# A change to a kernel

A Trainium2 kernel in Tile. Each change is traced through the code before it is run; then its result is given, and at the end why.

## The inputs

From the reference program:

~~~python
D_MODEL = 1024
BATCH = 1
SEQ = 1024
DEPTH = 2
GRID_W = 64
CTX_LEN = 256
N_MOD = 6
EPS = 1e-6
MLA_HEADS = 8
MLA_NOPE = 64
MLA_ROPE = 32
MLA_V = 64
MLA_Q_LORA = 256
MLA_KV_LORA = 128
ROPE_BASE = 10000.0
Q_BLOCK = 128
CONV_CH = 256
CONV_K = 31
HY_CH = 256
HY_ORDER = 2
HY_SHORT_K = 3
HY_EMB = 33
HY_BANDS = 16
HY_HID = 64
HY_DECAY_SLOW = 3.07
HY_DECAY_FAST = 15.35
MLA_OUT = MLA_HEADS * MLA_V
MIX_WIDTH = MLA_OUT + CONV_CH + HY_CH
OFF_KV = MLA_Q_LORA
OFF_CONV = OFF_KV + MLA_KV_LORA + MLA_ROPE
OFF_HY = OFF_CONV + 2 * CONV_CH
IN_COLS = OFF_HY + (HY_ORDER + 1) * HY_CH
N_EXPERTS = 16
EXPERT_FF = 1024
CAPACITY_FACTOR = 2
kernel_name = 'hybrid_mla_conformer_hyena_ec_block'
~~~

The reference program's inputs, by name, type and shape:

~~~text
x: float32 [1, 1024, 1024]
c: float32 [1, 1024]
ctx: float32 [1, 256, 1024]
c_ctx: float32 [1024]
mod_w: float32 [2, 1024, 6144]
mod_b: float32 [2, 6144]
norm1_g: float32 [2, 1024]
w_in: float32 [2, 1024, 1696]
q_a_g: float32 [2, 256]
w_q_b: float32 [2, 256, 768]
kv_a_g: float32 [2, 128]
w_kv_b: float32 [2, 128, 1024]
conv_dw_w: float32 [2, 31, 256]
conv_dw_b: float32 [2, 256]
conv_ln_g: float32 [2, 256]
conv_ln_b: float32 [2, 256]
hy_short_w: float32 [2, 3, 768]
hy_short_b: float32 [2, 768]
hy_w1: float32 [2, 33, 64]
hy_b1: float32 [2, 64]
hy_w2: float32 [2, 64, 64]
hy_b2: float32 [2, 64]
hy_w3: float32 [2, 64, 1024]
hy_sin_freq: float32 [2, 2, 64]
hy_decay: float32 [2, 256]
hy_skip: float32 [2, 2, 256]
group_norm_g: float32 [2, 1024]
w_out: float32 [2, 1024, 1024]
norm2_g: float32 [2, 1024]
router_w: float32 [2, 1024, 16]
w_gate: float32 [2, 16, 1024, 1024]
w_up: float32 [2, 16, 1024, 1024]
w_down: float32 [2, 16, 1024, 1024]
final_norm_g: float32 [1024]
~~~

## The kernel

This version passes the check below. Parts that the changes do not touch are left out, as marked.

~~~python
import math
from contextlib import ExitStack
import numpy as np
import concourse.bass as bass
import concourse.tile as tile
from concourse import bacc as _bacc
from concourse import mybir
from concourse.bass_utils import run_bass_kernel_spmd as _run
from concourse.masks import make_identity
F32 = mybir.dt.float32
F32R = mybir.dt.float32r
U32 = mybir.dt.uint32
AF = mybir.ActivationFunctionType
ALU = mybir.AluOpType
AX = mybir.AxisListType
EPS = 1e-6
ATT_SCALE = 96.0 ** -0.5
NPT = 16
HY0, HYN = 0, 5
PADW = 15 + 1024 + 15 + 256 + 15
def _bc(ap, n):
    return bass.AP(tensor=ap.tensor, offset=ap.offset, ap=[[0, n]] + [list(x) for x in ap.ap])
class Kernel:
    def __init__(self, nc, tc, A, out, es, dbg=None):
        self.nc, self.tc, self.A, self.out, self.dbg = nc, tc, A, out, dbg or {}
        self.T, self.S, self.V, self.G = nc.tensor, nc.scalar, nc.vector, nc.gpsimd
        self.pp = None
        self.dp = es.enter_context(tc.tile_pool(name="dram", bufs=1, space=bass.MemoryType.DRAM))
        self.cp = es.enter_context(tc.tile_pool(name="const", bufs=1))
        self.n = 0
    def pool(self, es, name, bufs=2):
        return es.enter_context(self.tc.tile_pool(name=name, bufs=bufs, reuse_waits="tile"))
    def banks(self, es, **tags):
        assert sum(tags.values()) <= 8
        self.n += 1
        pool = es.enter_context(self.tc.tile_pool(name=f"psum{self.n}", bufs=1, space=bass.MemoryType.PSUM, reuse_waits="tile"))
        def ps(tag, shape=(128, 512)):
            self.n += 1
            return pool.tile(list(shape), F32, name=f"{tag}{self.n}", tag=tag, bufs=tags[tag])
        return ps
    def t(self, pool, shape, dt, tag, bufs=None):
        self.n += 1
        return pool.tile(list(shape), dt, name=f"{tag}_{self.n}", tag=tag, bufs=bufs)
    def dump(self, name, ap):
        if name in self.dbg:
            self.nc.sync.dma_start(self.dbg[name], ap)
    def hilo(self, hi, lo, src, eng=None):
        self.S.activation(hi, src, AF.Copy)
        (eng or self.V).tensor_tensor(lo, src, hi.bitcast(F32), ALU.subtract)
    def mm3(self, out, ah, al, bh, bl, first, last):
        mm = self.T.matmul
        mm(out, ah, bh, start=first, stop=False, skip_group_check=True)
        mm(out, ah, bl, start=False, stop=False, skip_group_check=True)
        mm(out, al, bh, start=False, stop=last, skip_group_check=True)
    def mm(self, out, a, b, first=True, last=True):
        self.T.matmul(out, a, b, start=first, stop=last, skip_group_check=True)
    def rsqrt(self, out, ss):
        n = out.shape[-1]
        self.G.tensor_scalar(out, ss, EPS, None, ALU.add)
        self.G.tensor_tensor(out, out, self.mhalf[: out.shape[0], :n], ALU.pow)
# ... lines 61 to 79 left out
        self.gd = [self.t(d, [8, 2, 128, 3, 256], F32, f"gd{l}") for l in range(2)]
# ... lines 81 to 86 left out
        nc, A, V = self.nc, self.A, self.V
# ... lines 88 to 114 left out
    def sin(self, P, out, x, n):
        V = self.V
        k = self.t(P, [64, n], F32, "sk")
        MAGIC = 12582912.0
# ... lines 119 to 128 left out
    def filter_taps(self, l, F, P, ps):
        nc, A, S, V, G = self.nc, self.A, self.S, self.V, self.G
# ... lines 131 to 151 left out
        wk = (w1, w2)
        chunks = [(c, min(512, npos - c)) for c in range(0, npos, 512)]
        for k in range(2):
            K = 33 if k == 0 else 64
# ... lines 156 to 192 left out
    def spectra(self, F, P, ps, jobs, lo_t, nk, units, mats, er_, n, nrm_i):
        nc, A, S, V, G = self.nc, self.A, self.S, self.V, self.G
        J = []
# ... lines 196 to 214 left out
        for nm, s_, op in (("pe", "p", ALU.add), ("po", "p", ALU.subtract), ("qo", "q", ALU.subtract), ("qe", "q", ALU.add)):
# ... lines 216 to 231 left out
            for un, ex, m, kind, unit in units:
                if un != nm:
                    continue
                W = self.t(P, [128, 2, nk, 128], F32R, "fw", bufs=2)
# ... lines 236 to 251 left out
    def filters(self):
        A = self.A
        with ExitStack() as es:
            M = self.pool(es, "mod", 2)
            F = self.pool(es, "taps", 1)
# ... lines 257 to 261 left out
            with ExitStack() as es2:
                P = self.pool(es2, "mlp", 1)
# ... lines 264 to 271 left out
            P = self.pool(es, "spectra", 2)
# ... lines 273 to 284 left out
    def win(self, l, M):
        nc, A, S, V, G = self.nc, self.A, self.S, self.V, self.G
        last = l == 1
        with ExitStack() as es:
            H = self.pool(es, f"hT{l}", 1)
# ... lines 290 to 294 left out
            with ExitStack() as es2:
                P = self.pool(es2, f"qkv{l}", 2)
# ... lines 297 to 307 left out
                for g0, g1 in ((0, 4), (4, 8), (8, 10)):
                    ctx = g0 == 8
                    N = 128 * (g1 - g0)
                    xs = []
                    for i in range(g0, g1):
                        x = self.t(P, [128, 1024], F32, "xin", bufs=4)
                        if l == 0:
                            src = A["x"][128 * i:128 * i + 128] if not ctx else A["ctx"][128 * (i - 8):128 * (i - 8) + 128]
                        else:
                            src = self.xd[0][128 * i:128 * i + 128]
                        nc.sync.dma_start(x, src)
                        junk = self.t(P, [128, 1024], F32, "junk", bufs=1)
                        st = self.t(P, [128, 1], F32, "st", bufs=4)
# ... lines 321 to 323 left out
                        V.tensor_scalar(x, x, r, None, ALU.mult)
                        xs.append(x)
                    a, b = (2, 3) if ctx else (0, 1)
                    for k in range(8):
                        p = ps("t")
                        for i, x in enumerate(xs):
                            self.T.transpose(p[:, 128 * i:128 * i + 128], x.rearrange("p (f k) -> p k f", k=8)[:, k, :], self.ident)
                        sl = slice(128 * g0, 128 * g0 + N)
# ... lines 332 to 334 left out
                        V.tensor_tensor(hl[:, k, sl], v[:, :N], hh[:, k, sl].bitcast(F32), ALU.subtract)
                    noq = ctx and last
                    c0 = 256 if noq else 0
                    tq = [None if noq and f < 2 else ps("q") for f in range(4)]
                    for i in range(g0, g1):
                        p = ps("mm")
                        for k in range(8):
                            self.mm3(p[:, c0:448], hh[:, k, 128 * i:128 * i + 128], hl[:, k, 128 * i:128 * i + 128],
                                     wh[:, k, c0:448], wl[:, k, c0:448], k == 0, k == 7)
                        st = self.t(P, [128, 2], F32, "st2", bufs=4)
                        r = self.t(P, [128, 2], F32, "rst2", bufs=4)
# ... lines 346 to 351 left out
                        if not noq:
                            S.activation(u[:, 0:256], p[:, 0:256], AF.Copy, scale=r[:, 0:1])
                        S.activation(u[:, 256:384], p[:, 256:384], AF.Copy, scale=r[:, 1:2])
                        if ctx:
                            V.tensor_copy(u[:, 384:416], p[:, 384:416])
# ... lines 357 to 361 left out
                        for f in range(4):
                            if tq[f] is None:
                                continue
                            w = 128 if f < 3 else 32
                            self.T.transpose(tq[f][0:w, 128 * j:128 * j + 128], u[:, 128 * f:128 * f + w], self.ident)
                    for f in range(3):
                        if tq[f] is None:
                            continue
                        dh, dl = (M["qh"][:, f, sl], M["ql"][:, f, sl]) if f < 2 else (M["kvh"][:, sl], M["kvl"][:, sl])
                        S.activation(dh, tq[f][:, :N], AF.Copy, scale=gq[:, f:f + 1])
                        V.scalar_tensor_tensor(dl, tq[f][:, :N], gq[:, f:f + 1], dh.bitcast(F32), ALU.mult, ALU.subtract)
                    S.activation(M["kr"][64:96, sl], tq[3][0:32, :N], AF.Copy)
                    V.tensor_tensor(M["kr"][96:128, sl], tq[3][0:32, :N], M["kr"][64:96, sl].bitcast(F32), ALU.subtract)
            with ExitStack() as es2:
                P = self.pool(es2, f"wfm{l}", 2)
                ps = self.banks(es2, mm=8)
                nc.scalar.dma_start(M["tab"], A["k_tab"])
                sc = self.t(P, [128, 6, 4], F32, "scols", bufs=1)
                nc.sync.dma_start(sc, A["hy_short"][l])
                pad = M["pad"]
                V.memset(pad, 0.0)
                chunks = [(0, 512), (512, 512)] + ([] if last else [(1024, 256)])
                th = None
                for m in range(10):
                    wr = self.t(P, [128, 8, 128], F32, "wfr")
                    nc.sync.dma_start(wr, A["w_fm"][l][m])
                    wh = self.t(P, [128, 8, 128], F32R, "wfh")
                    wl = self.t(P, [128, 8, 128], F32R, "wfl")
                    self.hilo(wh, wl, wr)
                    pss = []
                    for c, N in chunks:
                        p = ps("mm")
                        for k in range(8):
                            self.mm3(p[:, :N], wh[:, k, :], wl[:, k, :], hh[:, k, c:c + N], hl[:, k, c:c + N], k == 0, k == 7)
                        pss.append(p)
                    if m in (0, 2):
                        th = self.t(P, [128, 1280], F32, "th")
# ... lines 399 to 404 left out
                    else:
# ... lines 406 to 415 left out
                        V.scalar_tensor_tensor(b, pss[1][:, 0:1], sc[:, h, 2:3], b, ALU.mult, ALU.add)
                        n = 1024 if last else 1280
                        nc.sync.dma_start(self.zd[l][h][:, :n], z[:, :n])
                nc.sync.dma_start(M["cw"], A["conv_cols"][l])
# ... lines 420 to 422 left out
    def taps(self, l, M, P):
        S, V, G = self.S, self.V, self.G
        n = 1024 if l == 1 else 1024 + 15 + 256
        pad, w, w2 = M["pad"], M["cw"], M["cw2"]
        for k in range(31):
            for ct in range(2):
                a, x = M["cacc"][:, ct, :n], pad[:, ct, k:k + n]
                if k == 0:
                    S.activation(a, x, AF.Identity, bias=w[:, ct, 31:32], scale=w2[:, ct, 0:1])
                elif ct == 1 and k < NPT:
                    t = self.t(P, [128, 1295], F32, "tap", bufs=2)[:, :n]
                    S.activation(t, x, AF.Copy, scale=w2[:, ct, k:k + 1])
                    G.tensor_tensor(a, a, t, ALU.add)
                else:
                    V.scalar_tensor_tensor(a, x, w2[:, ct, k:k + 1], a, ALU.mult, ALU.add)
    def conv(self, l, M, P, ps):
        nc, S, V = self.nc, self.S, self.V
        acc, w2 = M["cacc"], M["cw2"]
        for i in range(10 if l == 0 else 8):
            o = 128 * i if i < 8 else 1039 + 128 * (i - 8)
            p = ps("ha")
            for ct in range(2):
                self.T.transpose(p[:, 128 * ct:128 * ct + 128], acc[:, ct, o:o + 128], self.ident)
            bs = self.t(P, [128, 6], F32, "bs", bufs=2)
            mv = self.t(P, [128, 2], F32, "mv", bufs=2)
            r = self.t(P, [128, 1], F32, "cr", bufs=2)
            V.bn_stats(bs, p[:, 0:256])
            V.bn_aggr(mv, bs)
            self.rsqrt(r, mv[:, 1:2])
            xh = self.t(P, [128, 2, 256], F32, "m1y")[:, 0]
            V.tensor_scalar(xh, p[:, 0:256], mv[:, 0:1], r, ALU.subtract, ALU.mult)
            pb = ps("hx", (128, 2, 128))
            zz = self.t(P, [128, 3, 256], F32, "gt", bufs=2)[:, 0:1].rearrange("p a (b c) -> p (a b) c", b=2)
            for ct in range(2):
                self.T.transpose(pb[:, ct, :], xh[:, 128 * ct:128 * ct + 128], self.ident)
            for ct in range(2):
                S.activation(zz[:, ct, :], pb[:, ct, :], AF.Identity, bias=w2[:, ct, 33:34], scale=w2[:, ct, 32:33])
            th = self.t(P, [128, 2, 256], F32, "m2y")[:, 0].rearrange("p (b c) -> p b c", b=2)
            S.activation(th, zz, AF.Tanh)
            V.scalar_tensor_tensor(zz, th, 1.0, zz, ALU.add, ALU.mult)
            nc.sync.dma_start(self.yd[l][2][0:2, :, 128 * i:128 * i + 128].rearrange("c p t -> p c t"), zz)
    def mla(self, l, M):
        nc, A, S, V, G = self.nc, self.A, self.S, self.V, self.G
        last = l == 1
        with ExitStack() as es:
            P = self.pool(es, f"mla{l}", 2)
            H = self.pool(es, f"hy{l}", 1)
            ps = self.banks(es, s=2, o=1, p=2, hx=1, ha=2)
            tab = M["tab"]
            def operand(nm, n):
                return tuple(self.t(P, [128, n], F32R, f"{nm}{x}", bufs=1) for x in "hl")
            Q3 = {0: operand("Q0", 1024)}
            K2 = [operand("K0", 1280)]
            Q3[2] = operand("Q2", 1024)
            C2 = [] if last else [operand(f"QC{i}", 256) for i in range(2)]
            K2.append(operand("K1", 1280))
            Q3[1] = operand("Q1", 1024)
            def fixed(K, Qs):
                if K:
                    S.activation(K[0][64:96, :], M["kr"][64:96, :].bitcast(F32), AF.Copy)
                    S.activation(K[1][64:96, :], M["kr"][96:128, :].bitcast(F32), AF.Copy)
                    G.memset(K[0][96:128, :].bitcast(F32), 1.0)
                    G.memset(K[1][96:128, :].bitcast(F32), 0.0)
                for Q in Qs:
                    for x in Q:
                        G.memset(x[96:128, :].bitcast(F32), 0.0)
            def values(i):
                wr, wh, wl = (self.t(P, [128, 512], dt, "pt", bufs=6)[:, :256] for dt in (F32, F32R, F32R))
                nc.scalar.dma_start(wr, A["w_v"][l][:, 256 * i:256 * i + 256])
                self.hilo(wh, wl, wr)
                for k in range(10):
                    p = ps("p")[:, :256]
                    s = slice(128 * k, 128 * k + 128)
                    self.mm3(p, M["kvh"][:, s], M["kvl"][:, s], wh, wl, True, True)
                    v = Vt[k] = self.t(P, [128, 256], F32, f"Vt{k}", bufs=1)
                    S.activation(v, p, AF.Copy)
            Vt = [None] * 10
            def queries(h):
                self.queries(P, ps, l, h, M, Q3[h % 3], C2[h % 2] if C2 else None, tab)
            def keys(h):
                self.keys(P, ps, l, h, M, K2[h % 2], Q3[h % 3], C2[h % 2] if C2 else None)
            queries(0)
            fixed(K2[0], [Q3[0]] + C2[:1])
            keys(0)
            fixed(K2[1], [Q3[1]] + C2[1:])
            values(0)
            queries(1)
            keys(1)
            fixed(None, [Q3[2]])
            hy = None
            for h in range(8):
                if h == 4:
                    values(1)
                if h % 2 == 0 and not last:
                    self.attend(P, ps, l, [(h + j, K2[j], C2[j], 0, 256, 1024) for j in range(2)], Vt, range(8, 10))
                if h < 6:
                    queries(h + 2)
                self.attend(P, ps, l, [(h, K2[h % 2], Q3[h % 3], c, 512, c) for c in (0, 512)], Vt, range(10))
                if h < 6:
                    keys(h + 2)
                if h == 0:
                    self.conv(l, M, H, ps)
                if h >= HY0:
                    if hy is None:
                        hy = self.hyena(l, M, H, ps)
                    for _ in range(100 if h == 7 else HYN):
                        if next(hy, 1) == 1:
                            break
    def queries(self, P, ps, l, h, M, Q, QC, tab):
        nc, A, S, V, G = self.nc, self.A, self.S, self.V, self.G
        wr = self.t(M["pool"], [128, 2, 128], F32, "wq")
        nc.scalar.dma_start(wr, A["w_q"][l][h])
        wh = self.t(P, [128, 2, 128], F32R, "wqh", bufs=1)
        wl = self.t(P, [128, 2, 128], F32R, "wql", bufs=1)
        self.hilo(wh, wl, wr)
        for c, N in ((0, 512), (512, 512), (1024, 256))[: 3 if QC else 2]:
            p = ps("p")
            s = slice(c, c + N)
            for k in range(2):
                self.mm3(p[:, :N], wh[:, k, :], wl[:, k, :], M["qh"][:, k, s], M["ql"][:, k, s], k == 0, k == 1)
            if c < 1024:
                tq = self.t(P, [96, 512], F32, "tq", bufs=1)
                t2 = self.t(P, [96, 512], F32, "tq2", bufs=1)
                V.tensor_tensor(tq, p[0:96, :], tab[0:96, s], ALU.mult)
                V.tensor_tensor(t2[64:96, :], p[96:128, :], tab[96:128, s], ALU.mult)
                G.tensor_tensor(tq[64:96, :], tq[64:96, :], t2[64:96, :], ALU.add)
                self.hilo(Q[0][0:96, s], Q[1][0:96, s], tq)
            else:
                self.hilo(QC[0][0:96, :], QC[1][0:96, :], p[0:96, :N])
    def keys(self, P, ps, l, h, M, K, Q, QC):
        nc, A = self.nc, self.A
        wr = self.t(M["pool"], [128, 64], F32, "wk")
        nc.scalar.dma_start(wr, A["w_k"][l][h])
        wh = self.t(P, [128, 64], F32R, "wkh")
        wl = self.t(P, [128, 64], F32R, "wkl")
        self.hilo(wh, wl, wr)
        for c, N in ((0, 512), (512, 512), (1024, 256)):
            p = ps("p")
            s = slice(c, c + N)
            self.mm3(p[0:64, :N], wh, wl, M["kvh"][:, s], M["kvl"][:, s], True, True)
            self.hilo(K[0][0:64, s], K[1][0:64, s], p[0:64, :N])
        self.largest(P, ps, K, Q, 1024, 0, 1280, h == 0)
        if QC:
            self.largest(P, ps, K, QC, 256, 1024, 256, h == 0)
    def largest(self, P, ps, K, Q, nq, k0, nk, first):
        V = self.V
        qt = nq // 128
        kch = [(c, min(512, k0 + nk - c)) for c in range(k0, k0 + nk, 512)]
        mx = self.t(P, [128, 8, 3], F32, "mx")
        for n, (c, N) in enumerate(kch):
            for q in range(qt):
                p = ps("s" if first else "p")
                self.mm(p[:, :N], Q[0][0:96, 128 * q:128 * q + 128], K[0][0:96, c:c + N])
                V.tensor_reduce(mx[:, q, n:n + 1], p[:, :N], AX.X, ALU.max)
        m1 = self.t(P, [128, 8], F32, "m1")
        V.tensor_reduce(m1[:, :qt], mx[:, :qt, :len(kch)], AX.X, ALU.max)
        V.tensor_scalar(m1[:, :qt], m1[:, :qt], -1.0, None, ALU.mult)
        for c in range(0, nq, 512):
            N = min(512, nq - c)
            p = ps("p")
            for q in range(c // 128, (c + N) // 128):
                self.T.transpose(p[0:1, 128 * q - c:128 * q - c + 128], m1[:, q:q + 1], self.ident)
            self.S.activation(Q[0][96:97, c:c + N], p[0:1, :N], AF.Copy)
    def attend(self, P, ps, l, lanes, Vt, kts):
        nc, A, S, V, G = self.nc, self.A, self.S, self.V, self.G
        N = lanes[0][4]
        tail = lanes[0][0] == lanes[1][0] == 7
        oacc = ps("o")
        sums = [[], []]
        def add(eng, a, b):
            sm = self.t(P, [128, 512], F32, "psum", bufs=4)
            eng.tensor_tensor(sm[:, :N], a[:, :N], b[:, :N], ALU.add)
            return sm
        for n, kt in enumerate(kts):
            pts = []
            s = slice(128 * kt, 128 * kt + 128)
            for hd, K, Q, c, _, _ in lanes:
                p = ps("s")
                self.mm3(p[:, :N], K[0][:, s], K[1][:, s], Q[0][:, c:c + N], Q[1][:, c:c + N], True, True)
                pt = self.t(P, [128, 512], F32, "pt", bufs=6)
                S.activation(pt[:, :N], p[:, :N], AF.Exp, scale=ATT_SCALE)
                pts.append(pt)
            for i, pt in enumerate(pts):
                hd = lanes[i][0]
                self.mm(oacc[64 * i:64 * i + 64, :N], Vt[kt][:, 64 * (hd % 4):64 * (hd % 4) + 64], pt[:, :N], n == 0, kt == kts[-1])
            if n % 2 == 0:
                prev = pts
                continue
            for i in range(2):
                sm = add(V if tail and n > 8 else G, prev[i], pts[i])
                if n > 1:
                    sm = add(V if tail and n > 8 else G, sums[i], sm)
                sums[i] = sm
        den = ps("p")
        for i in range(2):
            self.mm(den[64 * i:64 * i + 64, :N], self.ones, sums[i][:, :N])
        rd = self.t(P, [128, 512], F32, "rd", bufs=1)
        V.reciprocal(rd[:, :N], den[:, :N])
        o = rd
        V.tensor_tensor(o[:, :N], oacc[:, :N], rd[:, :N], ALU.mult)
        for i, (hd, _, _, _, _, at) in enumerate(lanes):
            r = 64 * (hd % 2)
            (nc.scalar if tail else nc.sync).dma_start(self.yd[l][hd // 6][hd // 2 % 3][r:r + 64, at:at + N], o[64 * i:64 * i + 64, :N])
    def hyena(self, l, M, P, ps):
        nc, A, S, V, G = self.nc, self.A, self.S, self.V, self.G
        last = l == 1
        n = 1024 if last else 1280
        MP = M["pool"]
        v = self.t(MP, [128, 2, 1295], F32, "cacc")
        G.dma_start(v[:, :, :n], self.zd[l][0:2, :, :n].rearrange("h p t -> p h t"))
        fe = self.t(MP, [128, 1280], F32, "kr")[:, :1024].rearrange("p (c t) -> p c t", c=2)
        pad = self.t(MP, [128, 2, PADW], F32, "pad").rearrange("p a b -> p (a b)")
        EO = pad[:, 0:2048].rearrange("p (c s t) -> p c s t", c=2, s=2)
        cx = pad[:, 2048:2048 + 512].rearrange("p (s c t) -> p s c t", s=2, c=2)
        def table(src):
            t = self.t(P, [128, 2, 512], F32R, "ht", bufs=6)[:, :, :src.shape[2] * src.shape[3]].rearrange("p h (k m) -> p h k m", k=src.shape[2])
            G.dma_start(t, src)
            return t[:, 0], t[:, 1]
        def split(T, p, sl):
            self.hilo(T[(slice(None), 0) + sl], T[(slice(None), 1) + sl], p)
        def product(px, gt, u, w):
            x = px.rearrange("p (s c) -> p s c", s=2)
            m1 = self.t(P, [128, 2, 256], F32, "m1y", bufs=1)[:, :, :w]
            m2 = self.t(P, [128, 2, 256], F32, "m2y", bufs=1)[:, :, :w]
            re = gt[:, 0:3:2, :] if u == 0 else gt[:, 0:1, :].to_broadcast([128, 2, w])
            V.tensor_tensor(m1, x, re, ALU.mult)
            V.tensor_tensor(m2, x[:, ::-1, :], gt[:, 1:2, :].to_broadcast([128, 2, w]), ALU.mult)
            G.tensor_tensor(m1[:, 0], m1[:, 0], m2[:, 0], ALU.add)
            G.tensor_tensor(m1[:, 1], m1[:, 1], m2[:, 1], ALU.subtract)
            yh = self.t(P, [128, 2, 256], F32R, "yh", bufs=1)[:, :, :w]
            yl = self.t(P, [128, 2, 256], F32R, "yl", bufs=1)[:, :, :w]
            self.hilo(yh, yl, m1)
            return yh, yl
        def load_g(u, gd, o, c=slice(0, 256)):
            w = 3 if u == 0 else 2
            g = self.t(P, [128, 3, 256], F32, "gt", bufs=2)[:, :, c]
            G.dma_start(g[:, 0:w, :], gd[u, o, :, 0:w, c])
            return g
        for o in range(2):
            for ct in range(2):
                V.tensor_tensor(fe[:, ct], v[:, ct, 511::-1], v[:, ct, 512:1024], ALU.add)
                V.tensor_tensor(v[:, ct, 0:512], v[:, ct, 0:512], v[:, ct, 1023:511:-1], ALU.subtract)
            for blk, (fw, ci, si) in enumerate(((("C2", "S2"), "C2i", "S2i"), (("C4", "C4"), "C4", "C4"))):
                T = self.t(P, [128, 2, 2, 2, 256], F32R, "hT", bufs=2)
                D = {}
                for nm in fw + (ci, si):
                    if nm not in D:
# ... lines 670 to 685 left out
                pe, oe = ps("ha"), ps("ha")
                for j in range(2):
                    u = 2 * blk + j
                    g = load_g(u, self.gd[l], o)
                    p = ps("hx")
                    c = slice(128 * j, 128 * j + 128)
                    for i, nm in enumerate(fw):
                        for b in range(2):
                            self.mm3(p[:, 256 * i:256 * i + 256], D[nm][0][:, b, c], D[nm][1][:, b, c], T[:, 0, b, i], T[:, 1, b, i], b == 0, b == 1)
                    yh, yl = product(p, g, u, 256)
                    for ct in range(2):
                        c = slice(128 * ct, 128 * ct + 128)
                        for acc, s, Dm in ((pe, 0, D[ci]), (oe, 1, D[si])):
                            self.mm3(acc[:, 256 * ct:256 * ct + 256], yh[:, s, c], yl[:, s, c], Dm[0][:, j, :], Dm[1][:, j, :], j == 0 and ct == 0, j == 1)
                    yield
                for ct in range(2):
                    e, q = EO[:, ct, 0], EO[:, ct, 1]
                    a, b = pe[:, 256 * ct:256 * ct + 256], oe[:, 256 * ct:256 * ct + 256]
                    if blk == 0:
                        S.activation(e[:, 0:256], a, AF.Copy)
                        S.activation(q[:, 0:256], b, AF.Copy)
                    else:
                        V.tensor_tensor(e[:, 511:255:-1], e[:, 0:256], a, ALU.subtract)
# ... lines 709 to 711 left out
            D = [table(A["k_C45"][:, :, b:b + 1, :]) for b in range(4)]
            for ct in range(2):
                T = self.t(P, [128, 2, 4, 2, 128], F32R, "hT", bufs=2)
                for i, src in enumerate((v[:, ct, 0:512], fe[:, ct])):
                    p = ps("hx", (128, 4, 128))
                    for b in range(4):
                        self.T.transpose(p[:, b, :], src[:, 128 * b:128 * b + 128], self.ident)
                    split(T, p, (slice(None), i))
                pP, pQ = ps("ha"), ps("ha")
                for j in range(4):
                    g = load_g(4 + j, self.gd[l], o, slice(128 * ct, 128 * ct + 128))
                    p = ps("hx")[:, 0:256]
                    c = slice(128 * j, 128 * j + 128)
                    for b in range(4):
                        self.mm3(p, D[b][0][:, 0, c], D[b][1][:, 0, c], T[:, 0, b], T[:, 1, b], b == 0, b == 3)
                    yh, yl = product(p, g, 4 + j, 128)
                    for acc, s in ((pQ, 0), (pP, 1)):
                        self.mm3(acc, yh[:, s], yl[:, s], D[j][0][:, 0], D[j][1][:, 0], j == 0, j == 3)
                    yield
                e, q = EO[:, ct, 0], EO[:, ct, 1]
                V.tensor_tensor(e, e, pP[:, ::-1], ALU.add)
                V.tensor_tensor(q, q, pQ, ALU.add)
                y = v[:, ct]
                V.tensor_tensor(y[:, 0:512], e, q, ALU.add)
                V.tensor_tensor(y[:, 1023:511:-1], e, q, ALU.subtract)
# ... lines 737 to 741 left out
            if not last:
                T = self.t(P, [128, 2, 2, 256], F32R, "hT", bufs=2)
# ... lines 744 to 751 left out
                    for ct in range(2):
                        self.T.transpose(p[:, i, 128 * ct:128 * ct + 128], cx[:, i, ct], self.ident)
                split(T, p, ())
                pq = ps("ha")
                for u, (cd, sd, ic, is_, dc_, ds_) in enumerate(((0, 1, 4, 5, 0, 1), (2, 3, 2, 3, 1, 0))):
                    g = load_g(u, self.gdc, o)
                    p = ps("hx")
                    for s, m, i in ((0, cd, dc_), (1, sd, ds_)):
                        self.mm3(p[:, 256 * s:256 * s + 256], dc[m][0], dc[m][1], T[:, 0, i], T[:, 1, i], True, True)
                    yh, yl = product(p, g, u, 256)
                    for ct in range(2):
                        c = slice(128 * ct, 128 * ct + 128)
                        for s, m in ((0, ic), (1, is_)):
                            a = 256 * ct + 128 * (s if u == 0 else 1 - s)
                            self.mm3(pq[:, a:a + 128], yh[:, s, c], yl[:, s, c], dc[m][0], dc[m][1], u == 0 and s == 0 and ct == 0, u == 1)
                    yield
                x = self.t(P, [128, 512], F32, "hg", bufs=1).rearrange("p (c t) -> p c t", c=2)
                G.dma_start(x, self.zd[l][2 + 2 * o:4 + 2 * o, :, 1024:1280].rearrange("h p t -> p h t"))
                for ct in range(2):
                    a = cx[:, 0, ct]
                    S.activation(a, pq[:, 256 * ct + 128:256 * ct + 256], AF.Copy)
                    b = pq[:, 256 * ct:256 * ct + 128]
                    y = v[:, ct, 1024:1280]
# ... lines 775 to 779 left out
    def wout(self, l, R):
        nc, A, S, V, G = self.nc, self.A, self.S, self.V, self.G
        last = l == 1
        nt = 8 if last else 10
        with ExitStack() as es:
            PO = self.pool(es, f"woo{l}", 1)
            P = self.pool(es, f"wo{l}", 2)
            PR = self.pool(es, f"worows{l}", 1)
            PW = self.pool(es, f"woraw{l}", 1)
            PJ = PR if last else P
# ... lines 790 to 792 left out
            rows = {}
            for s in range(1 if last else 2):
                for v in (2, 4, 3):
                    r = self.t(PR, [128, 1024], F32, f"row{v}_{s}", bufs=1)
                    nc.gpsimd.dma_start(r, _bc(self.modd[l][v, s], 128))
                    rows[v, s] = r
            wh, wl = ([self.t(PW if k > 5 - l and x == "l" else PO, [128, 1024], F32R, f"wo{x}{k}", bufs=1) for k in range(8)] for x in "hl")
            rw = self.t(PW, [128, 8, 32], F32, "rw", bufs=1)
            V.memset(rw, 0.0)
# ... lines 802 to 804 left out
            for k in range(8):
                wr = self.t(PW, [128, 1024], F32, "wor", bufs=5)
                nc.sync.dma_start(wr, A["w_o"][l][:, k, :])
                S.activation(wh[k], wr, AF.Copy, scale=gn[:, k:k + 1])
                V.scalar_tensor_tensor(wl[k], wr, gn[:, k:k + 1], wh[k].bitcast(F32), ALU.mult, ALU.subtract)
            for i in list(range(8, nt)) + list(range(8)):
                s = int(i >= 8)
                if i % 2 == 0:
                    y, yh, yl = (self.t(P, [128, 8, 256], dt, f"{nm}{i // 2 % 2}", bufs=1) for nm, dt in (("yin", F32), ("yhh", F32R), ("yll", F32R)))
                    for j, a, b in ((2, 4, 8), (0, 0, 3), (1, 3, 4)):
                        nc.sync.dma_start(y[:, a:b], self.yd[l][j].rearrange("k p t -> p k t")[:, :, 128 * i:128 * i + 256])
                        self.hilo(yh[:, a:b], yl[:, a:b], y[:, a:b])
                    sq3 = self.t(P, [128, 4, 256], F32, "ysq3", bufs=1)
                    sq = self.t(P, [128, 4, 256], F32, "ysq", bufs=1)
# ... lines 819 to 828 left out
                for g in range(3):
                    self.mm(pst[:, g:g + 1], sq3[:, g, c:c + 128], self.ones[:, 0:1])
                for g, (a, b, w) in enumerate(groups):
                    V.tensor_scalar(st[:, g:g + 1], pst[:, g:g + 1], 1.0 / w, None, ALU.mult)
                r = self.t(P, [128, 3], F32, "rst3")
                self.rsqrt(r, st)
                x = self.t(P, [128, 1024], F32, "xres", bufs=2)
                if l == 0:
                    src = A["x"][128 * i:128 * i + 128] if not s else A["ctx"][128 * (i - 8):128 * (i - 8) + 128]
                else:
                    src = self.xd[0][128 * i:128 * i + 128]
                nc.sync.dma_start(x, src)
                for c2 in range(2):
                    d = slice(512 * c2, 512 * c2 + 512)
                    pg = []
                    for a, b, _ in (groups[1], groups[2], groups[0]):
                        p = ps("mm")
                        for k in range(a, b):
                            self.mm3(p, yh[:, k, c:c + 128], yl[:, k, c:c + 128], wh[k][:, d], wl[k][:, d], k == a, k == b - 1)
                        pg.append(p)
                    t1 = self.t(P, [128, 512], F32, "wt1")
                    S.activation(t1, pg[0], AF.Copy, scale=r[:, 1:2])
                    V.scalar_tensor_tensor(t1, pg[1], r[:, 2:3], t1, ALU.mult, ALU.add)
                    V.scalar_tensor_tensor(t1, pg[2], r[:, 0:1], t1, ALU.mult, ALU.add)
# ... lines 853 to 865 left out
                for b in range(2):
                    p = ps("tp", (128, 4, 128))
                    for k in range(4):
                        self.T.transpose(p[:, k, :], h.rearrange("p (f k) -> p k f", k=8)[:, 4 * b + k, :], self.ident)
                    S.activation(hT[:, 4 * b:4 * b + 4, :], p, AF.Copy)
                pl = ps("rt")
                for k in range(8):
# ... lines 873 to 884 left out
    def route(self, l, R, ps, tag, s, ar, wk):
        nc, A, S, V, G = self.nc, self.A, self.S, self.V, self.G
# ... lines 887 to 890 left out
        mx = self.t(R["pool"], [128, nt], F32, f"rmx{s}")
        row = lambda x: x.unsqueeze(2).to_broadcast([128, nt, 16])
        V.tensor_reduce(mx, lg, AX.X, ALU.max)
        V.tensor_tensor(aff, lg, row(mx), ALU.subtract)
# ... lines 895 to 905 left out
        for r in range(cap // 8):
            src = ar if r == 0 else wk
            V.max(m8, src)
            V.match_replace(wk, m8, src, -1.0)
# ... lines 910 to 915 left out
        chosen = V.tensor_copy(R["slot"][:, ts, :].rearrange("p a b -> p (a b)"), p[:, :16 * nt])
# ... lines 917 to 922 left out
    def moe(self, l, R):
        nc, A, S, V, G = self.nc, self.A, self.S, self.V, self.G
        last = l == 1
        with ExitStack() as es:
            P = self.pool(es, f"moe{l}", 2)
# ... lines 928 to 938 left out
            E = [dict() for _ in range(16)]
# ... lines 940 to 976 left out
            def tokens(e):
                d = E[e]
                xh = self.t(P, [128, 8, 128], F32R, "xh")
                xl = self.t(P, [128, 8, 128], F32R, "xl")
                for b in range(2):
                    p = ps("dt", (128, 4, 128))
                    for k in range(4):
                        self.T.transpose(p[:, k, :], d["xg"].rearrange("p (f k) -> p k f", k=8)[:, 4 * b + k, :], self.ident)
                    self.hilo(xh[:, 4 * b:4 * b + 4, :], xl[:, 4 * b:4 * b + 4, :], p)
                d["x"] = (xh, xl)
                if not last and e > 0:
                    tokens_ctx(e)
            def tokens_ctx(e):
                d = E[e]
                d["xc"] = self.t(P, [128, 8, 32], F32, "xcT")
                p = ps("dt")
                for k in range(8):
                    self.T.transpose(p[:, 32 * k:32 * k + 32], d["xgc"].rearrange("p (f k) -> p k f", k=8)[:, k, :], self.ident[0:32, 0:32])
                S.activation(d["xc"].rearrange("p a b -> p (a b)"), p[:, 0:256], AF.Copy)
            def weights(nm, e, kh):
                w = self.t(P, [128, 4, 1024], F32, "raw", bufs=6 if last else 4)
                nc.sync.dma_start(w, A[nm][l, e].rearrange("(p k) n -> p k n", k=8)[:, 4 * kh:4 * kh + 4, :])
                return w
            def product(w, kh, x, accs):
                for kk in range(4):
                    wh = self.t(P, [128, 1024], F32R, "mwh", bufs=6)
                    wl = self.t(P, [128, 1024], F32R, "mwl", bufs=6)
                    self.hilo(wh, wl, w[:, kk, :])
                    k = 4 * kh + kk
                    for c in range(2):
                        d = slice(512 * c, 512 * c + 512)
                        self.mm3(accs[c], x[0][:, k, :], x[1][:, k, :], wh[:, d], wl[:, d], k == 0, k == 7)
            def raw(e, m, kh):
                return E[e]["raw"][m + (2 * kh if e == 0 else 0)]
            def up(e, kh, m):
                d = E[e]
                if kh == 0:
                    d.setdefault("acc", []).append([ps("acc") for _ in range(2)])
                if e > 0:
                    if m == 0:
                        d["raw"] = []
                    d["raw"].append(weights(("w_gate", "w_up")[m], e, kh))
                product(raw(e, m, kh), kh, d["x"], d["acc"][m])
            def up_ctx(e, kh):
                d = E[e]
                if kh == 0:
                    d["pc"] = ps("cx")
                for kk in range(4):
                    k = 4 * kh + kk
                    for m in range(2):
                        for c in range(2):
                            r = 32 * (2 * m + c)
                            self.mm(d["pc"][r:r + 32, :], d["xc"][:, k, :], raw(e, m, kh)[:, kk, 512 * c:512 * c + 512], k == 0, k == 7)
# ... lines 1030 to 1125 left out
    def final(self):
        nc, A, S, V, G = self.nc, self.A, self.S, self.V, self.G
        with ExitStack() as es:
            P = self.pool(es, "fin", 4)
# ... lines 1130 to 1142 left out
    def run(self, stop=None):
# ... lines 1144 to 1148 left out
        for l in range(2):
            with ExitStack() as es:
                MP = self.pool(es, f"mix{l}", 1)
                M = {"qh": self.t(MP, [128, 2, 1280], F32R, "qh"), "ql": self.t(MP, [128, 2, 1280], F32R, "ql"),
# ... lines 1153 to 1164 left out
            with ExitStack() as es:
                RP = self.pool(es, f"rt{l}", 1)
                R = {"pool": RP, "lg": self.t(RP, [128, 10, 16], F32, "lg"), "aff": self.t(RP, [128, 10, 16], F32, "aff"),
# ... lines 1168 to 1176 left out
def _r12(a):
    m, e = np.frexp(a)
    return np.ldexp(np.rint(np.ldexp(m, 12)), e - 12).astype(np.float32)
def _parts(a):
    hi = _r12(a)
    lo = _r12(a - hi.astype(np.float64))
    return hi, lo
def _mat(a):
    t, f = a.shape
    return np.stack([p.reshape(t // 128, 128, f).transpose(1, 0, 2) for p in _parts(a)], axis=1).copy()
def _constants():
# ... lines 1188 to 1205 left out
    k["k_iota"] = np.tile(ii(1, 129, dtype=np.float32), (128, 1))
    k["k_tid"] = ii(1280, dtype=np.float32).reshape(10, 128).T.copy()
    k["k_half"] = np.repeat(ii(2, dtype=np.float32), 32)[:, None].copy()
    row, col = np.repeat(ii(16, dtype=np.float32), 64), np.tile(ii(64, dtype=np.float32), 16)
# ... lines 1210 to 1214 left out
    tab = np.ones((128, 1024), np.float32)
# ... lines 1216 to 1263 left out
    def dct(h):
        t, m = ii(h)[:, None], ii(h)[None]
        c4 = np.cos(pi * (((2 * t + 1) * (2 * m + 1)) % (8 * h)) / (4 * h))
        s4 = np.sin(pi * (((2 * t + 1) * (2 * m + 1)) % (8 * h)) / (4 * h))
        c2 = np.cos(pi * (((2 * t + 1) * m) % (4 * h)) / (2 * h))
        mm = np.where(m == 0, h, m)
        s2 = np.sin(pi * (((2 * t + 1) * mm) % (4 * h)) / (2 * h))
        c2i, s2i = c2.T.copy(), s2.T.copy()
        c2i[0] *= 0.5
        s2i[0] *= 0.5
        return c4, s4, c2, s2, c2i, s2i
# ... lines 1275 to 1281 left out
_SWAP = np.concatenate([np.concatenate([ii + 8 + np.arange(8), ii + np.arange(8)]) for ii in (0, 16)])
def arrays(**I):
    I = {k: np.ascontiguousarray(np.asarray(v)) for k, v in I.items()}
    L = 2
# ... lines 1286 to 1291 left out
    kr = 384
# ... lines 1293 to 1297 left out
    wq = I["w_q_b"].reshape(L, 2, 128, 8, 96)
    wq = np.concatenate([wq, wq[..., 64:96][..., _SWAP]], axis=-1)
# ... lines 1300 to 1314 left out
def kernel(**inputs):
    a = arrays(**inputs)
    nc = _bacc.Bacc("TRN2", target_bir_lowering=False, num_devices=1)
    A = {n: nc.dram_tensor(f"in_{n}_dram", v.shape, mybir.dt.from_np(v.dtype), kind="ExternalInput").ap()
         for n, v in a.items()}
    out = nc.dram_tensor("out_0_dram", (1, 1024, 1024), F32, kind="ExternalOutput").ap()
    with tile.TileContext(nc, schedule_with_timeline_sim=True) as tc, ExitStack() as es:
        Kernel(nc, tc, A, out.rearrange("b t f -> (b t) f"), es).run()
    r = _run(nc, [{f"in_{n}_dram": v for n, v in a.items()}], core_ids=[0])
    return r.results[0]["out_0_dram"]
~~~

## The check

Each version is built for the chip and then run in the instruction-level simulator with its race detector on. The run must end, and the outputs must be finite and agree with the reference within bounds. A version can fail by a data race, a semaphore race, a deadlock, NaN or inf, wrong values, a read of memory that it has not written, or a refusal by the build. The simulator fills memory that was never written with NaN and refuses most reads of bytes that still belong to an earlier tile. Tile gives a tile its slot at its first write; tiles of one tag take their slots in the order in which the code first writes them, while other ready work may be reordered; a deadlock over slots is found when the kernel is built.

## Change 1, to the kernel above

~~~diff
--- before.py
+++ after.py
@@ -452,7 +452,7 @@
             xh = self.t(P, [128, 2, 256], F32, "m1y")[:, 0]
             V.tensor_scalar(xh, p[:, 0:256], mv[:, 0:1], r, ALU.subtract, ALU.mult)
             pb = ps("hx", (128, 2, 128))
-            zz = self.t(P, [128, 3, 256], F32, "gt", bufs=2)[:, 0:1].rearrange("p a (b c) -> p (a b) c", b=2)
+            zz = self.t(P, [128, 2, 256], F32, "gt", bufs=2)[:, 0:1].rearrange("p a (b c) -> p (a b) c", b=2)
             for ct in range(2):
                 self.T.transpose(pb[:, ct, :], xh[:, 128 * ct:128 * ct + 128], self.ident)
             for ct in range(2):
@@ -471,20 +471,18 @@
             tab = M["tab"]
             def operand(nm, n):
                 return tuple(self.t(P, [128, n], F32R, f"{nm}{x}", bufs=1) for x in "hl")
-            Q3 = {0: operand("Q0", 1024)}
-            K2 = [operand("K0", 1280)]
-            Q3[2] = operand("Q2", 1024)
-            C2 = [] if last else [operand(f"QC{i}", 256) for i in range(2)]
-            K2.append(operand("K1", 1280))
-            Q3[1] = operand("Q1", 1024)
-            def fixed(K, Qs):
-                if K:
-                    S.activation(K[0][64:96, :], M["kr"][64:96, :].bitcast(F32), AF.Copy)
-                    S.activation(K[1][64:96, :], M["kr"][96:128, :].bitcast(F32), AF.Copy)
-                    G.memset(K[0][96:128, :].bitcast(F32), 1.0)
-                    G.memset(K[1][96:128, :].bitcast(F32), 0.0)
-                for Q in Qs:
-                    for x in Q:
+            K3, Q3, C3 = {}, {}, {}
+            for i in (0, 2, 1):
+                K3[i], Q3[i] = operand(f"K{i}", 1280), operand(f"Q{i}", 1024)
+                C3[i] = None if last else operand(f"QC{i}", 256)
+            def fixed(i):
+                K = K3[i]
+                S.activation(K[0][64:96, :], M["kr"][64:96, :].bitcast(F32), AF.Copy)
+                S.activation(K[1][64:96, :], M["kr"][96:128, :].bitcast(F32), AF.Copy)
+                G.memset(K[0][96:128, :].bitcast(F32), 1.0)
+                G.memset(K[1][96:128, :].bitcast(F32), 0.0)
+                for Q in (Q3[i], C3[i]):
+                    for x in Q or ():
                         G.memset(x[96:128, :].bitcast(F32), 0.0)
             def values(i):
                 wr, wh, wl = (self.t(P, [128, 512], dt, "pt", bufs=6)[:, :256] for dt in (F32, F32R, F32R))
@@ -497,29 +495,24 @@
                     v = Vt[k] = self.t(P, [128, 256], F32, f"Vt{k}", bufs=1)
                     S.activation(v, p, AF.Copy)
             Vt = [None] * 10
-            def queries(h):
-                self.queries(P, ps, l, h, M, Q3[h % 3], C2[h % 2] if C2 else None, tab)
-            def keys(h):
-                self.keys(P, ps, l, h, M, K2[h % 2], Q3[h % 3], C2[h % 2] if C2 else None)
-            queries(0)
-            fixed(K2[0], [Q3[0]] + C2[:1])
-            keys(0)
-            fixed(K2[1], [Q3[1]] + C2[1:])
+            def prepare(h):
+                i = h % 3
+                if h < 3:
+                    fixed(i)
+                self.queries(P, ps, l, h, M, Q3[i], C3[i], tab)
+                self.keys(P, ps, l, h, M, K3[i], Q3[i], C3[i])
+            prepare(0)
             values(0)
-            queries(1)
-            keys(1)
-            fixed(None, [Q3[2]])
+            prepare(1)
             hy = None
             for h in range(8):
                 if h == 4:
                     values(1)
+                if h < 6:
+                    prepare(h + 2)
+                self.attend(P, ps, l, [(h, K3[h % 3], Q3[h % 3], c, 512, c) for c in (0, 512)], Vt, range(10))
                 if h % 2 == 0 and not last:
-                    self.attend(P, ps, l, [(h + j, K2[j], C2[j], 0, 256, 1024) for j in range(2)], Vt, range(8, 10))
-                if h < 6:
-                    queries(h + 2)
-                self.attend(P, ps, l, [(h, K2[h % 2], Q3[h % 3], c, 512, c) for c in (0, 512)], Vt, range(10))
-                if h < 6:
-                    keys(h + 2)
+                    self.attend(P, ps, l, [(h + j, K3[(h + j) % 3], C3[(h + j) % 3], 0, 256, 1024) for j in range(2)], Vt, range(8, 10))
                 if h == 0:
                     self.conv(l, M, H, ps)
                 if h >= HY0:
@@ -553,8 +546,8 @@
         nc, A = self.nc, self.A
         wr = self.t(M["pool"], [128, 64], F32, "wk")
         nc.scalar.dma_start(wr, A["w_k"][l][h])
-        wh = self.t(P, [128, 64], F32R, "wkh")
-        wl = self.t(P, [128, 64], F32R, "wkl")
+        wh = self.t(P, [128, 64], F32R, "wkh", bufs=1)
+        wl = self.t(P, [128, 64], F32R, "wkl", bufs=1)
         self.hilo(wh, wl, wr)
         for c, N in ((0, 512), (512, 512), (1024, 256)):
             p = ps("p")
@@ -588,11 +581,7 @@
         N = lanes[0][4]
         tail = lanes[0][0] == lanes[1][0] == 7
         oacc = ps("o")
-        sums = [[], []]
-        def add(eng, a, b):
-            sm = self.t(P, [128, 512], F32, "psum", bufs=4)
-            eng.tensor_tensor(sm[:, :N], a[:, :N], b[:, :N], ALU.add)
-            return sm
+        sums = [None, None]
         for n, kt in enumerate(kts):
             pts = []
             s = slice(128 * kt, 128 * kt + 128)
@@ -605,15 +594,14 @@
             for i, pt in enumerate(pts):
                 hd = lanes[i][0]
                 self.mm(oacc[64 * i:64 * i + 64, :N], Vt[kt][:, 64 * (hd % 4):64 * (hd % 4) + 64], pt[:, :N], n == 0, kt == kts[-1])
-            if n % 2 == 0:
-                prev = pts
-                continue
-            for i in range(2):
-                sm = add(V if tail and n > 8 else G, prev[i], pts[i])
-                if n > 1:
-                    sm = add(V if tail and n > 8 else G, sums[i], sm)
+            for i, pt in enumerate(pts):
+                if n == 0:
+                    sums[i] = pt
+                    continue
+                sm = sums[i] if n > 1 else self.t(P, [128, 512], F32, "psum", bufs=3)
+                (V if tail and n > 8 else G).tensor_tensor(sm[:, :N], sums[i][:, :N], pt[:, :N], ALU.add)
                 sums[i] = sm
-        den = ps("p")
+        den = ps("s")
         for i in range(2):
             self.mm(den[64 * i:64 * i + 64, :N], self.ones, sums[i][:, :N])
         rd = self.t(P, [128, 512], F32, "rd", bufs=1)
@@ -635,17 +623,21 @@
         EO = pad[:, 0:2048].rearrange("p (c s t) -> p c s t", c=2, s=2)
         cx = pad[:, 2048:2048 + 512].rearrange("p (s c t) -> p s c t", s=2, c=2)
         def table(src):
-            t = self.t(P, [128, 2, 512], F32R, "ht", bufs=6)[:, :, :src.shape[2] * src.shape[3]].rearrange("p h (k m) -> p h k m", k=src.shape[2])
+            t = self.t(P, [128, 2, 512], F32R, "ht", bufs=4)[:, :, :src.shape[2] * src.shape[3]].rearrange("p h (k m) -> p h k m", k=src.shape[2])
             G.dma_start(t, src)
             return t[:, 0], t[:, 1]
         def split(T, p, sl):
             self.hilo(T[(slice(None), 0) + sl], T[(slice(None), 1) + sl], p)
-        def product(px, gt, u, w):
+        def product(px, gt, w):
             x = px.rearrange("p (s c) -> p s c", s=2)
             m1 = self.t(P, [128, 2, 256], F32, "m1y", bufs=1)[:, :, :w]
             m2 = self.t(P, [128, 2, 256], F32, "m2y", bufs=1)[:, :, :w]
-            re = gt[:, 0:3:2, :] if u == 0 else gt[:, 0:1, :].to_broadcast([128, 2, w])
-            V.tensor_tensor(m1, x, re, ALU.mult)
+            gt, rs = gt
+            if rs is None:
+                V.tensor_tensor(m1, x, gt[:, 0:1].to_broadcast([128, 2, w]), ALU.mult)
+            else:
+                V.tensor_tensor(m1[:, 0], x[:, 0], gt[:, 0], ALU.mult)
+                V.tensor_tensor(m1[:, 1], x[:, 1], rs, ALU.mult)
             V.tensor_tensor(m2, x[:, ::-1, :], gt[:, 1:2, :].to_broadcast([128, 2, w]), ALU.mult)
             G.tensor_tensor(m1[:, 0], m1[:, 0], m2[:, 0], ALU.add)
             G.tensor_tensor(m1[:, 1], m1[:, 1], m2[:, 1], ALU.subtract)
@@ -654,10 +646,13 @@
             self.hilo(yh, yl, m1)
             return yh, yl
         def load_g(u, gd, o, c=slice(0, 256)):
-            w = 3 if u == 0 else 2
-            g = self.t(P, [128, 3, 256], F32, "gt", bufs=2)[:, :, c]
-            G.dma_start(g[:, 0:w, :], gd[u, o, :, 0:w, c])
-            return g
+            g = self.t(P, [128, 2, 256], F32, "gt", bufs=2)[:, :, c]
+            G.dma_start(g, gd[u, o, :, 0:2, c])
+            if u > 0:
+                return g, None
+            g3 = self.t(P, [128, 256], F32, "gt3", bufs=1)
+            G.dma_start(g3, gd[u, o, :, 2, c])
+            return g, g3
         for o in range(2):
             for ct in range(2):
                 V.tensor_tensor(fe[:, ct], v[:, ct, 511::-1], v[:, ct, 512:1024], ALU.add)
@@ -692,7 +687,7 @@
                     for i, nm in enumerate(fw):
                         for b in range(2):
                             self.mm3(p[:, 256 * i:256 * i + 256], D[nm][0][:, b, c], D[nm][1][:, b, c], T[:, 0, b, i], T[:, 1, b, i], b == 0, b == 1)
-                    yh, yl = product(p, g, u, 256)
+                    yh, yl = product(p, g, 256)
                     for ct in range(2):
                         c = slice(128 * ct, 128 * ct + 128)
                         for acc, s, Dm in ((pe, 0, D[ci]), (oe, 1, D[si])):
@@ -724,7 +719,7 @@
                     c = slice(128 * j, 128 * j + 128)
                     for b in range(4):
                         self.mm3(p, D[b][0][:, 0, c], D[b][1][:, 0, c], T[:, 0, b], T[:, 1, b], b == 0, b == 3)
-                    yh, yl = product(p, g, 4 + j, 128)
+                    yh, yl = product(p, g, 128)
                     for acc, s in ((pQ, 0), (pP, 1)):
                         self.mm3(acc, yh[:, s], yl[:, s], D[j][0][:, 0], D[j][1][:, 0], j == 0, j == 3)
                     yield
@@ -758,7 +753,7 @@
                     p = ps("hx")
                     for s, m, i in ((0, cd, dc_), (1, sd, ds_)):
                         self.mm3(p[:, 256 * s:256 * s + 256], dc[m][0], dc[m][1], T[:, 0, i], T[:, 1, i], True, True)
-                    yh, yl = product(p, g, u, 256)
+                    yh, yl = product(p, g, 256)
                     for ct in range(2):
                         c = slice(128 * ct, 128 * ct + 128)
                         for s, m in ((0, ic), (1, is_)):
~~~

### Trace

1. Hunks, in order.
 - conv: tag "gt" tile goes from [128,3,256] to [128,2,256], sliced `[:, 0:1]`.
 - mla operands: three K, Q and QC sets, K3/Q3/C3, tags K0-K2, Q0-Q2, QC0-QC2; `fixed(i)` covers one whole set.
 - mla loop: `prepare(h)` = fixed, queries, keys; `prepare(h + 2)` moves before attend(h), and the context attend moves after it.
 - keys: "wkh" and "wkl" drop to one slot.
 - attend: the pairwise tree becomes a running sum; "psum" 4 → 3 slots; `den` moves from PSUM tag "p" to "s".
 - hyena: "ht" 6 → 4 slots; `product` loses `u`; `load_g` returns a pair with new tag "gt3"; three call sites change.

2. conv. `zz` is `[:, 0:1].rearrange("p a (b c) -> p (a b) c", b=2)`, so [128,2,128] out of plane 0. Plane 0 exists in the smaller tile, and every "gt" tile printed now has the same size. Nothing else of that tile is read.

3. Set rotation. Head h uses set h % 3. Could prepare(h+2) overwrite a set still to be read?
 - Start: prepare(0) → set 0, prepare(1) → set 1.
 - h=0: prepare(2) → set 2; attend(0) reads set 0; context attend (heads 0, 1) reads sets 0 and 1.
 - h=1: prepare(3) → set 0. Its readers, attend(0) and the context pair, are both earlier in the code. attend(1) reads set 1.
 - h=2: prepare(4) → set 1, whose last reader was attend(1). attend(2) reads set 2; context (2, 3) reads sets 2 and 0, which hold heads 2 and 3.
 - h=4: prepare(6) → set 0; head 3 was finished at h=3. Context (4, 5) reads sets 1 and 2.
 - h=5: prepare(7) → set 1, after head 4. h=6: context (6, 7) reads sets 0 and 1. h=7: attend(7) reads set 1.
 Every read finds its own head; the write-after-read orders fall to Tile's dependency tracking.

4. Constant rows. `if h < 3: fixed(i)` touches sets 0, 1, 2 once each. It writes K rows 64:96 from `M["kr"]`, K rows 96:128 with 1.0 (hi) and 0.0 (lo), and Q and QC rows 96:128 with 0. Queries then write rows 0:96, keys write K rows 0:64, and largest writes `Q[0][96:97]`. largest reads `K[0][0:96, ...]`, so it needs rows 64:96; fixed now precedes it in prepare. Heads 3 to 7 rewrite only rows 0:64 of K, 0:96 of Q and row 96 of Q hi, so the other constants survive. No row of the 128-row score matmul is unwritten. In layer 1 C3[i] is None, and `for x in Q or ()` skips it; `3 if QC else 2` and `if QC:` take None too.

5. `M["kr"]` has a later tenant: hyena takes `self.t(MP, [128, 1280], F32, "kr")` in a one-slot pool. Is the third fixed early enough? fixed(2) runs in prepare(2) at h=0; `hy = self.hyena(...)` and its first `next` come at the end of that same iteration. The old reader is therefore ahead of the new first write, and the release is reachable. "cacc" and "pad" are retaken after conv, as in the code order shown.

6. values(1) at h=4 stays ahead of every attend of heads 4 to 7. With `256 * i` columns and `64 * (hd % 4)`, heads 0-3 need values(0): context (2, 3) runs at h=2 and attend(3) at h=3. At h=4 context (4, 5) follows values(1). Correct halves throughout.

7. attend sums. Main call, kts 0..9: n=0 sets `sums[i] = pt`; n=1 allocates "psum" and writes pt0+pt1; n=2..8 add in place; n=9 adds the last. Context call, kts 8, 9: n=0 and n=1 only, giving one sum of two. All N columns read by `den` are written. For the tail n=9 runs on V, after the G sums of the same tile; Tile orders the two engines. In place, input and output are the same elements on the same partitions, and each wait belongs to a tracked tile.

8. Slots in attend. "pt" has 6: n=0's two are held until the n=1 add, at most a few live. "psum" has 3, two per call: the next call's first sum takes slot 3, its second waits for the previous `den`. Can `den` wait on that call? `den = ps("s")` is written before any of the next call's "s" tiles. Its slot needs the exps of its own call's last scores, and these need pt slots freed by its own adds and PV matmuls, whose psum tiles already exist. The chain runs only backward. PSUM total stays s2+o1+p2+hx1+ha2 = 8. `den` writes partitions 0:64 and 64:128 with start on each; the Trainium skill's PSUM page states that the clear covers only the quadrants written, so the two do not disturb each other.

9. keys with one "wkh"/"wkl" slot: the next head's split waits for three earlier matmul groups, all earlier in the code. No loop of waits.

10. "ht" with 4 slots. Block 0 loads C2, S2, C2i, S2i: four live over both j. Block 1 loads C4 once through `if nm not in D`, and waits for a release of block 0. Then `D = [table(...) for b in range(4)]` needs four, after C4 is finished. The context part reads dc[0] to dc[5]; its loads are in left-out lines. If six separate tiles are loaded in index order, u=0's forward reads only dc[0] and dc[1], and u=1 does not read them: (2, 3, 2, 3). So the fifth and sixth loads wait on the u=0 forward matmuls, which need neither of those tables; other ready work may pass the waiting loads. If several matrices share one 512-wide tile, fewer slots are used. The exact packing is unseen; no cycle appears in the printed lines.

11. load_g and product. For u=0 the old code multiplied planes 0 and 2 (`gt[:, 0:3:2, :]`). Now m1[:,0] = x[:,0]·plane 0 and m1[:,1] = x[:,1]·g3, with `gd[u, o, :, 2, c]` in g3. u=0 occurs only in block 0 j=0 and in context u=0, both with the default c of 256 columns, so g3 [128,256] matches w. For u>0, `gt[:, 0:1].to_broadcast([128, 2, w])` on a 3-D view is [128,1,w] broadcast, as before. Each V instruction has one PSUM input, x, within the VectorE limit. The three printed callers pass three arguments. "gt3" has one slot; its previous reader is an earlier V product.

12. Space, layer 0. Pool P: K2 +10240, QC2 +2048, psum -2048, wk splits -512. Pool H: ht -8192, gt -2048, gt3 +1024. Net +512 bytes; layer 1 nets -1536.
 P: Q 24576, K 30720, QC 6144, pt 12288, Vt 10240, wq splits 2048, wk splits 512, tq 4096, mx and m1 256, psum 6144, rd 2048 = 99072.
 H: m1y and m2y 4096, yh and yl 4096, gt 4096, gt3 1024, ht 16384, hT 16384, hg 2048 = 48128, plus conv's small tiles.
 M, partly unseen: about 62.7 KB (qh/ql 20480, kv 10240, kr 5120, tab 4096, pad 10600, cacc 10360, small ones).
 Together about 209,900 of about 212,800 bytes, with constants (identity 512, ones and others) still to add. Around 3000 bytes remain for them, so the fit is close but likely; the const pool is left out and the total cannot be finished.

13. Weighing. No stale set, unwritten row, wrong plane or cyclic wait was found. The remaining exposures are a space refusal from +512 bytes and the unseen dc packing under four "ht" slots. The riskiest new access is prepare(h+2) rewriting K3/Q3/C3 ahead of attend(h); `i = h % 3` closes it, since the set rewritten belongs to head h-1, whose attends are all earlier. The forecast is a pass.

Verdict before the run: it passes the check (chance of passing: 80 in 100).

### Result

The version passed the check.

## Why change 1 passed

A near version deadlocked:

~~~text
DeadlockException: Deadlock detected!
Tile psum_877_4288 (needed by I-4289, InstTensorTensor from kernel.py::587) is waiting for a slot of tag 'psum' of pool 'mla0' (bufs=3); all of that tag's slots are held by psum_866_4254, psum_867_4256, psum_876_4286.
Tile pt_893_4334 (needed by I-4335, InstActivation from kernel.py::596) is waiting for a slot of tag 'pt' of pool 'mla0' (bufs=6); all of that tag's slots are held by pt_871_4268, pt_875_4282, pt_881_4298, pt_883_4304, pt_885_4312, pt_887_4318.
Tile s896_4344 (needed by I-4345, InstMatmult from kernel.py::52) is waiting for a slot of tag 's' of pool 'psum668' (bufs=2); all of that tag's slots are held by s892_4330, s894_4336.
[cut]
~~~

From that version to this one:

~~~diff
--- before.py
+++ after.py
@@ -582,9 +582,5 @@
         tail = lanes[0][0] == lanes[1][0] == 7
         oacc = ps("o")
-        sums = [[], []]
-        def add(eng, a, b):
-            sm = self.t(P, [128, 512], F32, "psum", bufs=3)
-            eng.tensor_tensor(sm[:, :N], a[:, :N], b[:, :N], ALU.add)
-            return sm
+        sums = [None, None]
         for n, kt in enumerate(kts):
             pts = []
@@ -599,11 +595,10 @@
                 hd = lanes[i][0]
                 self.mm(oacc[64 * i:64 * i + 64, :N], Vt[kt][:, 64 * (hd % 4):64 * (hd % 4) + 64], pt[:, :N], n == 0, kt == kts[-1])
-            if n % 2 == 0:
-                prev = pts
-                continue
-            for i in range(2):
-                sm = add(V if tail and n > 8 else G, prev[i], pts[i])
-                if n > 1:
-                    sm = add(V if tail and n > 8 else G, sums[i], sm)
+            for i, pt in enumerate(pts):
+                if n == 0:
+                    sums[i] = pt
+                    continue
+                sm = sums[i] if n > 1 else self.t(P, [128, 512], F32, "psum", bufs=3)
+                (V if tail and n > 8 else G).tensor_tensor(sm[:, :N], sums[i][:, :N], pt[:, :N], ALU.add)
                 sums[i] = sm
         den = ps("s")
~~~

The tightest place is tag "psum", cut to `bufs=3` while each attend call keeps two running sums. The version that passes takes a new tile only at n == 1, by `sm = sums[i] if n > 1 else self.t(P, [128, 512], F32, "psum", bufs=3)`, and afterwards adds in place. A call therefore needs two slots, and its later adds need none; one slot is left over for the next call's first sum.

The near version's `add` took a fresh tile for `add(..., prev[i], pts[i])` and another for `add(..., sums[i], sm)`. When lane 0 merges, the two old sums and the new pair sum fill all three slots, and the merge result needs a fourth before any of them can be released. The message shows this: psum_877_4288 waits while psum_866_4254, psum_867_4256 and psum_876_4286 hold the tag. These are likely the two old sums and lane 0's pair sum. The "pt" and "s" waits in the message likely follow from it: unadded exponentials keep the six "pt" slots, and waiting activations keep both "s" banks.

In the kernel before the change the same tree had `bufs=4`, which gave the merge its fourth slot. The deciding rule comes from the code's slot counts and the message.

On a chip. No chip run of this version is shown, and a pass in the simulator leaves that open.

The trace in hindsight. The forecast was right. Step 8 decided it: two "psum" tiles per call, in-place adds, and waits that run only backward; step 7 supplies the in-place reading. Step 8 did not count the replaced tree against three slots, which needs four at a merge and is the near version's failure. Step 10 rested on the left-out loads of dc and assumed index order; step 12 estimated the unseen part of the mix pool and left the constants uncounted. The result settles both doubts as far as the build goes: the space fits, and four "ht" slots do not deadlock.

To carry over. When a change cuts the slots of an accumulator tag, count the tiles alive at the merge, with the result counted before its inputs are released. Adding in place keeps that count at one per lane.
